# A change to a kernel

A Trainium2 kernel in Tile. Each change is traced through the code before it is run; then its result is given, and at the end why.

## The inputs

From the reference program:

~~~python
D_MODEL = 1024
BATCH = 1
SEQ = 256
DEPTH = 2
HEAD_DIM = 64
SWA_HEADS = 8
SWA_KV_HEADS = 2
SWA_WINDOW = 128
SWA_BLOCK = SWA_WINDOW
RWKV_HEADS = 8
RWKV_DIM = RWKV_HEADS * HEAD_DIM
RWKV_W_LORA = 64
RWKV_A_LORA = 64
RWKV_G_LORA = 128
RWKV_GN_EPS = 64e-5
NSA_HEADS = 16
NSA_KV_HEADS = 4
CMP_LEN = 32
CMP_STRIDE = 16
CMP_HIDDEN = 256
SEL_LEN = 64
N_SEL = 8
NSA_WINDOW = 256
NSA_QBLOCK = 64
N_BRANCH = 3
D_FF = 2816
CONV_WIDTH = 3
NORM_EPS = 1e-6
N_EVEN = (DEPTH + 1) // 2
N_ODD = DEPTH // 2
SWA_Q_COLS = SWA_HEADS * HEAD_DIM
SWA_KV_COLS = SWA_KV_HEADS * HEAD_DIM
SWA_COLS = SWA_Q_COLS + 2 * SWA_KV_COLS
RWKV_SPLITS = (RWKV_DIM, RWKV_DIM, RWKV_DIM, RWKV_W_LORA, RWKV_A_LORA, RWKV_G_LORA)
RWKV_COLS = sum(RWKV_SPLITS)
HY_COLS = SWA_COLS + RWKV_COLS
HY_OUT = SWA_Q_COLS + RWKV_DIM
NSA_KV_COLS = NSA_KV_HEADS * HEAD_DIM
NSA_SPLITS = (NSA_HEADS * HEAD_DIM,) + (NSA_KV_COLS,) * 6 + (NSA_HEADS * N_BRANCH,)
NSA_COLS = sum(NSA_SPLITS)
N_MIXERS = 2
def setup_inputs(seed=0):
    out = dict(first_inputs(seed))
    for name, value in second_inputs(seed + 1).items():
        if name != "x":
            out[name + "_2"] = value
    return out
def setup_inputs(seed=0):
    import zlib
    import numpy as np
    out = dict(_drawn_inputs(seed))
    spreads = {}
    factors = {'swa_sinks': 2.867,
     'rwkv_ln_b': 5.994,
     'nsa_cmp_pos_k': 8.0,
     'ffn_conv_b': 6.701,
     'b_mod_2': 2.996,
     'ssd_conv_b_2': 8.0,
     'ssd_d_2': 8.0,
     'ssd_norm_g_2': 4.263,
     'mla_q_norm_g_2': 8.0,
     'mla_kv_norm_g_2': 8.0,
     'mla_w_uq_2': 2.71,
     'mla_q_head_g_2': 8.0,
     'mla_k_head_g_2': 8.0}
    for name, (base, spread) in spreads.items():
        noise = np.random.default_rng([zlib.crc32(name.encode()), seed]).standard_normal(out[name].shape)
        drawn = base * np.exp(spread * noise) if base else spread * noise
        out[name] = jnp.asarray(drawn.astype(out[name].dtype))
    for name, factor in factors.items():
        out[name] = (out[name] * factor).astype(out[name].dtype)
    return out
~~~

## The kernel

This version passes the check below. Parts that the changes do not touch are left out, as marked.

~~~python
import math
from contextlib import ExitStack
import numpy as np
import concourse.bass as bass
import concourse.tile as tile
from concourse import mybir
F32 = mybir.dt.float32
F32R = mybir.dt.float32r
I32 = mybir.dt.int32
AF = mybir.ActivationFunctionType
ALU = mybir.AluOpType
AX = mybir.AxisListType
PSUM = bass.MemoryType.PSUM
D_MODEL = 1024
T = 256
NC8 = 8
D_FF = 2816
EPS = 1e-6
NEG = -1.0e30
NRAW, NHL, K4, RW = 3, 2, 13, 10
class CB:
    def __init__(self):
        self.parts, self.off, self.n = [], {}, 0
    def add(self, name, a):
        a = np.asarray(a, np.float32).reshape(128, -1)
        self.off[name] = (self.n, a.shape[1])
        self.parts.append(a)
        self.n += a.shape[1]
# ... lines 29 to 33 left out
    same = (p // 64) == (j // 64)
# ... lines 35 to 71 left out
class Net:
    def __init__(self, ctx, tc, ins):
        self.tc = tc
        self.nc = tc.nc
        self.ins = ins
        self.cp = ctx.enter_context(tc.tile_pool(name="const", bufs=1))
        self.wp = ctx.enter_context(tc.tile_pool(name="weights", bufs=1))
        self.ap = ctx.enter_context(tc.tile_pool(name="acts", bufs=1))
        self.pp = ctx.enter_context(tc.tile_pool(name="psum", bufs=1, space=PSUM))
        self.dp = ctx.enter_context(tc.tile_pool(name="scratch", bufs=1, space=bass.MemoryType.DRAM))
        self.n = 0
        self.cols = {}
        self.consts()
    def uid(self, s):
        self.n += 1
        return f"{s}_{self.n}"
    def mm_ps(self):
        return self.pp.tile([128, 512], F32, name=self.uid("mm"), tag="mm", bufs=4)
    def acc_ps(self):
        return self.pp.tile([128, 512], F32, name=self.uid("ac"), tag="acc", bufs=4)
    def t(self, shape, name, dt=F32):
        n = int(np.prod(shape[1:]))
        tag, bufs = next((f"t{m}", b) for m, b in ((16, 24), (64, 12), (128, 8), (256, 12), (257, 2)) if n <= m)
        if n > 128 and n <= 256:
            tag = "k1"
        return self.ap.tile(list(shape), dt, name=self.uid(name), tag=tag, bufs=bufs)
    def k1(self, shape=(128, 256), dt=F32):
        return self.ap.tile(list(shape), dt, name=self.uid("k1"), tag="k1", bufs=12)
    def k2(self, shape=(128, 512)):
        return self.ap.tile(list(shape), F32, name=self.uid("k2"), tag="k2", bufs=5)
    def k4(self, shape=(128, 1024), dt=F32):
        return self.ap.tile(list(shape), dt, name=self.uid("k4"), tag="k4", bufs=K4)
    def rw(self, shape=(128, 1024)):
        return self.ap.tile(list(shape), F32, name=self.uid("rw"), tag="rw", bufs=RW)
    def consts(self):
        nc = self.nc
        cb = make_consts()
        self.cb = cb
        ct = self.cp.tile([128, cb.n], F32, name="constt")
        nc.sync.dma_start(ct, self.ins["const"])
        self.const = lambda n: ct[:, cb.off[n][0]:cb.off[n][0] + cb.off[n][1]]
        self.ident = self.const("ident")
        self.ones = self.cp.tile([128, 128], F32, name="ones")
        nc.vector.memset(self.ones, 1.0)
        self.mhalf = self.cp.tile([128, 64], F32, name="mhalf")
        nc.gpsimd.memset(self.mhalf, -0.5)
        self.hsel = []
        for h in range(2):
            s = self.cp.tile([128, 128], F32, name=f"hsel{h}")
            nc.vector.memset(s, 0.0)
            hs = slice(h * 64, h * 64 + 64)
            nc.vector.tensor_copy(s[hs, h * 64:h * 64 + 64], self.const("istk")[hs])
            self.hsel.append(s)
        self.sinks = self.cp.tile([128, 8], F32, name="sinks")
        if "swa_sinks" in self.ins:
            nc.sync.dma_start(self.sinks, self.ins["swa_sinks"].to_broadcast([128, 8]))
    def load_cols(self, items):
# ... lines 129 to 143 left out
        for name, ap, n in items:
            self.cols[name] = self.cp.tile([128, n], F32, name="col_" + name)
# ... lines 146 to 153 left out
    def weights(self, parts, n, shape, eng=None):
        nc = self.nc
        raw = self.wp.tile([128, n], F32, name=self.uid("raw"), tag="raw", bufs=NRAW)
        rv = shape(raw)
        for view, ap in parts:
            nc.sync.dma_start(view(rv), ap)
        hi = self.wp.tile([128, n], F32R, name=self.uid("hi"), tag="hi", bufs=NHL)
        lo = self.wp.tile([128, n], F32R, name=self.uid("lo"), tag="lo", bufs=NHL)
# ... lines 162 to 166 left out
        return shape(hi), shape(lo)
    def wchunk(self, W, k0, nk, c0, nc_):
        ap = W[k0 * 128:(k0 + nk) * 128, c0:c0 + nc_].rearrange("(k p) c -> p k c", p=128)
        return self.weights([(lambda v: v, ap)], nk * nc_, lambda x: x.rearrange("p (k c) -> p k c", k=nk))
    def mm3(self, out, wh, wl, ah, al, start, stop, **kw):
        nc = self.nc
        nc.tensor.matmul(out, wh, ah, start=start, stop=False, **kw)
        nc.tensor.matmul(out, wh, al, start=False, stop=False, **kw)
        nc.tensor.matmul(out, wl, ah, start=False, stop=stop, **kw)
    def split(self, src, hi, lo, eng="pool"):
        nc = self.nc
        nc.scalar.copy(hi, src)
        (nc.gpsimd if eng == "pool" else nc.vector).tensor_sub(lo, src, hi.bitcast(F32))
    def hl(self, n):
        m = max(1, n // 4)
        per = n // m
        if per == 2:
            a = self.k4([128, 2, 2, 256], F32R)
            return [a[:, 0, j] for j in range(2)], [a[:, 1, j] for j in range(2)]
        out = []
        for _ in range(2):
            ts_ = [self.k4([128, per, 256], F32R) for _ in range(m)]
            out.append([ts_[j // per][:, j % per] for j in range(n)])
        return out
    def rstd_bc(self, srcs, D=1024, eps=EPS):
        nc = self.nc
        acc = self.k1()
        for i, s in enumerate(srcs):
            if i == 0:
                nc.scalar.activation(acc, s, AF.Square)
            else:
                sq = self.k1()
                nc.scalar.activation(sq, s, AF.Square)
                nc.vector.tensor_add(acc, acc, sq)
        ps = self.mm_ps()
        for tt in range(2):
            nc.tensor.matmul(ps[:, tt * 128:(tt + 1) * 128], acc[:, tt * 128:(tt + 1) * 128], self.ones,
                             start=True, stop=True)
        v = self.t([128, 2], "rs2")
        nc.vector.tensor_scalar(v, ps[:, 0:256:128], 1.0 / D, eps, op0=ALU.mult, op1=ALU.add)
        r = self.t([128, 2], "rs2b")
        nc.gpsimd.tensor_tensor(r, v, self.mhalf[:, :2], op=ALU.pow)
        bc = self.mm_ps()
        for tt in range(2):
            nc.tensor.matmul(bc[:, tt * 128:(tt + 1) * 128], r[:, tt:tt + 1].to_broadcast([128, 128]), self.ident,
                             start=True, stop=True)
        rb = self.k1()
        nc.scalar.copy(rb, bc[:, :256])
        return rb
    def prenorm(self, x, g, tag="h"):
        nc = self.nc
        rb = self.rstd_bc([x[:, c, :] for c in range(8)])
        hh, hl = self.hl(8)
        for c in range(8):
            h = self.k1()
            nc.vector.scalar_tensor_tensor(h, x[:, c, :], g[:, c:c + 1], rb, op0=ALU.mult, op1=ALU.mult)
            self.split(h, hh[c], hl[c], "pool" if c % 2 else "dve")
        return hh, hl
    def postnorm_add(self, x, srcs, g):
        nc = self.nc
        rb = self.rstd_bc(srcs)
        for c in range(8):
            m = self.k1()
            nc.vector.scalar_tensor_tensor(m, srcs[c], g[:, c:c + 1], rb, op0=ALU.mult, op1=ALU.mult)
            (nc.gpsimd if c % 2 else nc.vector).tensor_add(x[:, c, :], x[:, c, :], m)
    def ffn(self, hh, hl, Wa, Wb, Wd, elem):
        nc = self.nc
        acc = [self.acc_ps() for _ in range(4)]
        nfc = D_FF // 128
        ng = nfc // 2
        ups = {}
        def up(g):
            ga = self.wchunk(Wa, 0, 8, g * 256, 256)
            gb = self.wchunk(Wb, 0, 8, g * 256, 256)
            ah, al = self.hl(2)
            for j in range(2):
                ps = []
                for (wh, wl) in (ga, gb):
                    p = self.mm_ps()
                    for k in range(8):
                        c = slice(j * 128, (j + 1) * 128)
                        self.mm3(p[:, :256], wh[:, k, c], wl[:, k, c], hh[k], hl[k], k == 0, k == 7)
                    ps.append(p)
                o = self.k1()
                elem(2 * g + j, ps[0][:, :256], ps[1][:, :256], o)
                self.split(o, ah[j], al[j], "pool")
            ups[g] = (ah, al)
        def down(g, last=False):
            wh, wl = self.wchunk(Wd, g * 2, 2, 0, 1024)
            ah, al = ups.pop(g)
            order = [(j, m) for m in range(8) for j in range(2)] if last else [(j, m) for j in range(2) for m in range(8)]
            for j, m in order:
                c = slice(m * 128, (m + 1) * 128)
                first = g == 0 and j == 0
                self.mm3(acc[m // 2][:, (m % 2) * 256:(m % 2) * 256 + 256], wh[:, j, c], wl[:, j, c],
                         ah[j], al[j], first and m % 2 == 0, g == ng - 1 and j == 1,
                         skip_group_check=True)
        for g in range(ng):
            up(g)
            if g:
                down(g - 1)
        down(ng - 1, True)
        return [acc[m // 2][:, (m % 2) * 256:(m % 2) * 256 + 256] for m in range(8)]
    def conv_ffn(self, x, layer):
        nc, ins = self.nc, self.ins
        cw = [self.cols[f"convw{layer}{i}"] for i in range(3)]
        cb = self.cols[f"convb{layer}"]
        hh, hl = self.prenorm(x, self.cols["ffn_pre"][:, layer * 8:layer * 8 + 8])
        W = ins["ffn_w_up"][layer]
        def elem(j, pa, pb, o):
            c = self.k1()
            nc.scalar.activation(c, pa, AF.Identity, bias=cb[:, j:j + 1], scale=cw[2][:, j:j + 1])
            nc.vector.scalar_tensor_tensor(c[:, 2:], pa[:, :254], cw[0][:, j:j + 1], c[:, 2:], op0=ALU.mult, op1=ALU.add)
            nc.vector.scalar_tensor_tensor(c[:, 1:], pa[:, :255], cw[1][:, j:j + 1], c[:, 1:], op0=ALU.mult, op1=ALU.add)
            gl = self.k1()
            nc.scalar.activation(gl, c, AF.Gelu_apprx_tanh)
            nc.vector.tensor_mul(o, gl, pb)
        m = self.ffn(hh, hl, W[:, :D_FF], W[:, D_FF:], ins["ffn_w_down"][layer], elem)
        self.postnorm_add(x, m, self.cols["ffn_post"][:, layer * 8:layer * 8 + 8])
    def load_x(self, src):
        nc = self.nc
        x = self.ap.tile([128, 8, 256], F32, name="xres", tag="xres", bufs=1)
        for tt in range(2):
            st = self.k4()
            nc.sync.dma_start(st, src[tt * 128:(tt + 1) * 128, :])
            for q in range(2):
                ps = self.mm_ps()
                for c in range(4):
                    nc.tensor.transpose(ps[:, c * 128:(c + 1) * 128], st[:, (q * 4 + c) * 128:(q * 4 + c + 1) * 128], self.ident)
                nc.scalar.copy(x[:, q * 4:q * 4 + 4, tt * 128:(tt + 1) * 128], ps.rearrange("p (c t) -> p c t", c=4))
        return x
    def store_x(self, x, dst):
        nc = self.nc
        for tt in range(2):
            st = self.k4()
            for q in range(2):
                ps = self.mm_ps()
                for c in range(4):
                    nc.tensor.transpose(ps[:, c * 128:(c + 1) * 128], x[:, q * 4 + c, tt * 128:(tt + 1) * 128], self.ident)
                nc.scalar.copy(st[:, q * 512:(q + 1) * 512], ps)
            nc.sync.dma_start(dst[tt * 128:(tt + 1) * 128, :], st)
    def all_cols(self):
        ins = self.ins
        f = lambda nm, r: ins[nm].rearrange(r + " -> (" + r + ")")
        it = [("mix_pre", f("mix_pre_g", "l d"), 16), ("mu", f("rwkv_mu", "l d"), 14)]
        for nm in ("w0", "a0", "k_k", "k_a", "ln_g", "ln_b"):
            it.append((nm, f("rwkv_" + nm, "l d"), 4))
        it.append(("r_k", f("rwkv_r_k", "l h d"), 4))
        for nm in ("mix_post", "ffn_pre", "ffn_post"):
            it.append((nm, f(nm + "_g", "l d"), 16))
        for l in range(2):
            it += [(f"convw{l}{i}", ins["ffn_conv_w"][l, i], 22) for i in range(3)]
            it.append((f"convb{l}", ins["ffn_conv_b"][l], 22))
        it.append(("norm_g", f("norm_g_2", "l s d"), 48))
        it += [(f"bmod{l}", ins["b_mod_2"][l], 72) for l in range(2)]
        it += [(f"ssd_cw{i}", ins["ssd_conv_w_2"][0, i], 32) for i in range(5)]
        it += [("ssd_cb", ins["ssd_conv_b_2"][0], 32), ("ssd_ng", ins["ssd_norm_g_2"][0], 16),
               ("mla_qg", ins["mla_q_norm_g_2"][0], 3), ("mla_kg", ins["mla_kv_norm_g_2"][0], 2)]
        self.load_cols(it)
        self.cond(ins["c_2"][0])
        self.ssd_cols()
    def hybrid(self, x, layer=0):
        nc, ins, col = self.nc, self.ins, self.cols
        C = self.const
        W = ins["hy_w_in"][0]
        hh, hl = self.prenorm(x, col["mix_pre"][:, layer * 8:layer * 8 + 8])
        def fm(wh, wl, c):
            p = self.mm_ps()
            for k in range(8):
                self.mm3(p[:, :256], wh[:, k, c], wl[:, k, c], hh[k], hl[k], k == 0, k == 7)
            return p[:, :256]
        zt = {}
        def mixed(j, p):
            z = self.t([128, 257], "zpad")
            nc.gpsimd.memset(z[:, 0:1], 0.0)
            nc.scalar.copy(z[:, 1:257], p)
            d = self.k1()
            nc.gpsimd.tensor_sub(d, z[:, 0:256], z[:, 1:257])
            return z, d
# ... lines 346 to 355 left out
        nc.scalar.activation(sg, sg, AF.Tanh, scale=0.5)
# ... lines 357 to 376 left out
        ps = [self.acc_ps() for _ in range(4)]
        for hf in range(2):
# ... lines 379 to 389 left out
        wh, wl = self.wchunk(W, 0, 8, 512, 256)
# ... lines 391 to 412 left out
        self.postnorm_add(x, m, col["mix_post"][:, layer * 8:layer * 8 + 8])
    def swa_rows(self, W, k0, v):
        if k0 >= 4:
            return [(v, W[k0 * 128:(k0 + 2) * 128, :].rearrange("(k p) c -> p k c", p=128))]
        out = []
        for half in range(2):
            r0 = half * 256 + k0 * 64
            out.append((v[half * 64:(half + 1) * 64], W[r0:r0 + 128, :].rearrange("(k d) c -> d k c", d=64)))
        return out
    def out_proj(self, oh, ol, W, rows, nk=8):
        acc = [self.acc_ps() for _ in range(4)]
        for k0 in range(0, nk, 2):
            n = 2048
            raw = self.wp.tile([128, n], F32, name=self.uid("raw"), tag="raw", bufs=NRAW)
# ... lines 427 to 437 left out
    def split_w(self, raw, n, shape):
        nc = self.nc
        hi = self.wp.tile([128, n], F32R, name=self.uid("hi"), tag="hi", bufs=NHL)
        lo = self.wp.tile([128, n], F32R, name=self.uid("lo"), tag="lo", bufs=NHL)
        for a in range(0, n, 1024):
            b = min(n, a + 1024)
            nc.scalar.copy(hi[:, a:b], raw[:, a:b])
            nc.vector.tensor_sub(lo[:, a:b], raw[:, a:b], hi[:, a:b].bitcast(F32))
        return shape(hi), shape(lo)
    def wpairs(self, W, k0, nk, c0):
        nc = self.nc
        n = nk * 512
        raw = self.wp.tile([128, n], F32, name=self.uid("raw"), tag="raw", bufs=NRAW)
        nc.sync.dma_start(raw.rearrange("p (k c) -> p k c", k=nk),
                          W[k0 * 128:(k0 + nk) * 128, c0:c0 + 512].rearrange("(k p) c -> p k c", p=128))
        hi = self.wp.tile([128, n], F32R, name=self.uid("hi"), tag="hi", bufs=NHL)
        lo = self.wp.tile([128, n], F32R, name=self.uid("lo"), tag="lo", bufs=NHL)
# ... lines 455 to 514 left out
        nc, C, col = self.nc, self.const, self.cols
        blk = C("blk")
# ... lines 517 to 564 left out
        nc.scalar.activation(wi, cum, AF.Exp, scale=-1.0)
# ... lines 566 to 575 left out
    def rwkv_heads(self, g, rt, kt, kap, bt, vT, cum, bon, g2, sg, out):
        nc, C, col, ident = self.nc, self.const, self.cols, self.ident
        blk, istk = C("blk"), C("istk")
        cs = (2 * g, 2 * g + 1)
# ... lines 580 to 602 left out
        dsc = self.dp.tile([64, 256], F32, name=self.uid("dsc"), tag="dsc", bufs=2)
# ... lines 604 to 621 left out
        msc = self.dp.tile([64, 256], F32, name=self.uid("msc"), tag="msc", bufs=2)
# ... lines 623 to 673 left out
        Z = self.rw([128, 2, 4, 128])
# ... lines 675 to 688 left out
        FH = self.rw([128, 2, 4, 128])
# ... lines 690 to 702 left out
        S = self.rw([128, 4, 4, 64])
        Sb = self.rw([128, 4, 2, 128])
        nc.gpsimd.memset(Sb, 0.0)
        sv = S.rearrange("p q (c h) i -> p q c h i", h=2)
# ... lines 707 to 764 left out
    def lane_ap(t, b):
        return t[b * 8:b * 8 + 8].rearrange("m (i j) -> i m j", i=16)
    def tok_major(self, parts, hh, hl, n):
        ps = [self.acc_ps() for _ in range(2)]
        for tt in range(2):
            ts_ = slice(tt * 128, (tt + 1) * 128)
            for k0, wh, wl in parts:
                for k in range(wh.shape[1]):
                    a = k0 + k
                    o = ps[tt][:, :n]
                    self.nc.tensor.matmul(o, hh[a][:, ts_], wh[:, k], start=a == 0, stop=False)
                    self.nc.tensor.matmul(o, hh[a][:, ts_], wl[:, k], start=False, stop=False)
                    self.nc.tensor.matmul(o, hl[a][:, ts_], wh[:, k], start=False, stop=a == 7)
        return ps
    def nsa(self, x, layer=1):
        nc, ins, col = self.nc, self.ins, self.cols
        C = self.const
        W = ins["nsa_w_in"][0]
        hh, hl = self.prenorm(x, col["mix_pre"][:, layer * 8:layer * 8 + 8])
        def fm(wh, wl, j):
            p = self.mm_ps()
            c = slice(j * 128, (j + 1) * 128)
            for k in range(8):
                self.mm3(p[:, :256], wh[:, k, c], wl[:, k, c], hh[k], hl[k], k == 0, k == 7)
            return p[:, :256]
# ... lines 790 to 855 left out
        self.postnorm_add(x, m, col["mix_post"][:, layer * 8:layer * 8 + 8])
    def nsa_rows(self, W, k0, v):
        pp, r0 = k0 // 4, k0 % 4
        out = []
        for half in range(2):
            a = (8 * pp + 4 * half + r0) * 64
            out.append((v[half * 64:(half + 1) * 64], W[a:a + 128, :].rearrange("(k d) c -> d k c", d=64)))
        return out
    def compress(self, cmp_):
        nc, ins = self.nc, self.ins
        kcz = self.k1([128, 2, 2, 64])
        nc.gpsimd.memset(kcz, 0.0)
        VC = [self.k1([128, 128]) for _ in range(2)]
        for v in VC:
            nc.gpsimd.memset(v, 0.0)
        for i, nm in enumerate("kv"):
# ... lines 872 to 878 left out
            X = self.k4([128, 16, 4, 16])
# ... lines 880 to 889 left out
            for b in range(2):
                raw = self.wp.tile([128, 2048], F32, name=self.uid("raw"), tag="raw", bufs=NRAW)
# ... lines 892 to 925 left out
        bias = C("cmpb").rearrange("p (q h c) -> p q h c", q=2, c=15)[:, qb]
# ... lines 927 to 1012 left out
    def cond(self, c_ap):
        nc = self.nc
        self.load_cols([("cvec", c_ap, 8)])
        c = self.cols["cvec"]
        th = self.t([128, 8], "cth")
        nc.scalar.activation(th, c, AF.Tanh, scale=0.5)
        nc.vector.tensor_scalar(th, th, 0.5, 0.5, op0=ALU.mult, op1=ALU.add)
        self.cnd = self.cp.tile([128, 8], F32, name="cond")
        nc.vector.tensor_mul(self.cnd, c, th)
        self.mod = [self.cp.tile([128, 72], F32, name=f"mod{i}") for i in range(2)]
    def mod_block(self, layer, blk):
        nc, ins = self.nc, self.ins
        W = ins["w_mod_2"][layer]
        acc = self.k4()
        for k0 in range(0, 8, 2):
            raw = self.wp.tile([128, 2048], F32, name=self.uid("raw"), tag="raw", bufs=NRAW)
            rv = raw.rearrange("p (k c) -> p k c", k=2)
            nc.sync.dma_start(rv, W[k0 * 128:(k0 + 2) * 128, blk * 1024:(blk + 1) * 1024].rearrange("(k p) c -> p k c", p=128))
            for k in range(2):
                cs = self.cnd[:, k0 + k:k0 + k + 1]
                if k0 + k == 0:
                    nc.scalar.mul(acc, rv[:, k, :], cs)
                else:
                    nc.vector.scalar_tensor_tensor(acc, rv[:, k, :], cs, acc, op0=ALU.mult, op1=ALU.add)
        for hf in range(2):
            p = self.mm_ps()
            for i in range(4):
                j = hf * 4 + i
                nc.tensor.matmul(p[:, i * 128:(i + 1) * 128], acc[:, j * 128:(j + 1) * 128], self.ones, start=True, stop=True)
            a = blk * 8 + hf * 4
            nc.vector.tensor_add(self.mod[layer][:, a:a + 4], p[:, 0:512:128], self.cols[f"bmod{layer}"][:, a:a + 4])
    def modulate(self, x, layer, sub):
        nc = self.nc
        mod = self.mod[layer]
        sh = mod[:, sub * 24:sub * 24 + 8]
        sc = mod[:, sub * 24 + 8:sub * 24 + 16]
        gs = self.t([128, 8], "gs")
        gi = (layer * 3 + sub) * 8
        nc.vector.scalar_tensor_tensor(gs, sc, 1.0, self.cols["norm_g"][:, gi:gi + 8], op0=ALU.add, op1=ALU.mult)
        rb = self.rstd_bc([x[:, c, :] for c in range(8)])
        hh, hl = self.hl(8)
        for c in range(8):
            h = self.k1()
            nc.vector.scalar_tensor_tensor(h, x[:, c, :], gs[:, c:c + 1], rb, op0=ALU.mult, op1=ALU.mult)
            nc.vector.tensor_scalar(h, h, sh[:, c:c + 1], None, op0=ALU.add)
            self.split(h, hh[c], hl[c], "pool" if c % 2 else "dve")
        return hh, hl
    def gated_add(self, x, srcs, layer, sub, w):
        nc = self.nc
        g = self.t([128, 8], "gcol")
        a = sub * 24 + 16
        nc.vector.tensor_scalar(g, self.mod[layer][:, a:a + 8], w, None, op0=ALU.mult)
        for c in range(8):
            nc.vector.scalar_tensor_tensor(x[:, c, :], srcs[c], g[:, c:c + 1], x[:, c, :], op0=ALU.mult, op1=ALU.add)
    def swiglu(self, x, layer, i):
        nc, ins = self.nc, self.ins
        sub = 2 * i
        hh, hl = self.modulate(x, layer, sub)
        def elem(j, pa, pb, o):
            s = self.k1()
            nc.scalar.activation(s, pa, AF.Silu)
            nc.vector.tensor_mul(o, s, pb)
        m = self.ffn(hh, hl, ins["ffn_w_gate_2"][layer, i], ins["ffn_w_up_2"][layer, i], ins["ffn_w_down_2"][layer, i], elem)
        self.gated_add(x, m, layer, sub, 0.5)
    def ssd(self, x, layer=0):
        nc, ins, col = self.nc, self.ins, self.cols
        C = self.const
        W = ins["ssd_w_in_2"][0]
        Wo = ins["ssd_w_out_2"][0]
        hh, hl = self.modulate(x, layer, 1)
        def fm(wh, wl, c):
            p = self.mm_ps()
            for k in range(8):
                self.mm3(p[:, :256], wh[:, k, c], wl[:, k, c], hh[k], hl[k], k == 0, k == 7)
            return p[:, :256]
        wh, wl = self.wchunk(W, 0, 8, 6208 - 128, 128)
# ... lines 1089 to 1093 left out
        bias, alog = self.dtcols[:, 0:1], self.dtcols[:, 1:2]
# ... lines 1095 to 1118 left out
        scr = self.dp.tile([64, 256], F32, name="cumscr", tag="cumscr", bufs=1)
        nc.sync.dma_start(scr, cu[hs])
        acc = [self.acc_ps() for _ in range(4)]
        cw, cb = self.cw_half, self.cb_half
        def conv(p, j, out):
            c = self.k1()
            w = lambda i: cw[:, i, j:j + 1]
            nc.scalar.activation(c, p, AF.Identity, bias=cb[:, j:j + 1], scale=w(2))
            stt = nc.vector.scalar_tensor_tensor
            stt(c[:, 1:], p[:, :255], w(1), c[:, 1:], op0=ALU.mult, op1=ALU.add)
            stt(c[:, 2:], p[:, :254], w(0), c[:, 2:], op0=ALU.mult, op1=ALU.add)
            stt(c[:, :255], p[:, 1:], w(3), c[:, :255], op0=ALU.mult, op1=ALU.add)
            stt(c[:, :254], p[:, 2:], w(4), c[:, :254], op0=ALU.mult, op1=ALU.add)
            th = self.k1()
            nc.scalar.activation(th, c, AF.Tanh)
            stt(out, th, 1.0, c, op0=ALU.add, op1=ALU.mult)
        st = {}
        def proj(g):
            parts = []
            raw = self.wp.tile([128, 2048], F32, name=self.uid("raw"), tag="raw", bufs=NRAW)
# ... lines 1139 to 1157 left out
        def quad(g):
# ... lines 1159 to 1172 left out
            for ub in range(2):
# ... lines 1174 to 1181 left out
                E = self.rw([128, 4, 2, 128])
# ... lines 1183 to 1192 left out
                M = self.rw([128, 4, 2, 128])
# ... lines 1194 to 1202 left out
            for i in range(2):
# ... lines 1204 to 1209 left out
                j = 2 * g + i
                nc.vector.scalar_tensor_tensor(y[:, i, :], bc[:, 2 + i, :], self.dcol[:, j:j + 1], p, op0=ALU.mult, op1=ALU.add)
                nc.vector.scalar_tensor_tensor(y[:, i, :], y[:, i, :], 0.5, sz[:, i, :], op0=ALU.mult, op1=ALU.mult)
            rb = self.rstd_bc([y[:, i, :] for i in range(2)], D=256)
            ah, al = self.hl(2)
            for i in range(2):
                j = 2 * g + i
                nc.vector.scalar_tensor_tensor(y[:, i, :], y[:, i, :], col["ssd_ng"][:, j:j + 1], rb, op0=ALU.mult, op1=ALU.mult)
                self.split(y[:, i, :], ah[i], al[i])
            st["o", g] = (ah, al)
        def outp(g, last):
            wh, wl = self.wchunk(Wo, g * 2, 2, 0, 1024)
            ah, al = st.pop(("o", g))
            order = [(j, m) for m in range(8) for j in range(2)] if last else [(j, m) for j in range(2) for m in range(8)]
            for j, m in order:
                c = slice(m * 128, (m + 1) * 128)
                self.mm3(acc[m // 2][:, (m % 2) * 256:(m % 2) * 256 + 256], wh[:, j, c], wl[:, j, c], ah[j], al[j],
                         g == 0 and j == 0 and m % 2 == 0, last and j == 1, skip_group_check=True)
# ... lines 1228 to 1238 left out
    def ssd_cols(self):
        nc, ins, col = self.nc, self.ins, self.cols
        self.ones256 = self.cp.tile([128, 256], F32, name="ones256")
        nc.gpsimd.memset(self.ones256, 1.0)
        self.cw_half = self.cp.tile([128, 5, 32], F32, name="cwh")
        self.cb_half = self.cp.tile([128, 32], F32, name="cbh")
        for i in range(5):
            nc.vector.tensor_scalar(self.cw_half[:, i, :], col[f"ssd_cw{i}"], 0.5, None, op0=ALU.mult)
        nc.vector.tensor_scalar(self.cb_half, col["ssd_cb"], 0.5, None, op0=ALU.mult)
        self.dtcols = self.cp.tile([128, 2], F32, name="dtcols")
        nc.sync.dma_start(self.dtcols[64:128, 0:1], ins["ssd_dt_bias_2"][0].rearrange("a (h o) -> (a h) o", o=1))
        nc.sync.dma_start(self.dtcols[64:128, 1:2], ins["ssd_a_log_2"][0].rearrange("a (h o) -> (a h) o", o=1))
        self.dcol = self.cp.tile([128, 16], F32, name="dcol")
        d = ins["ssd_d_2"]
        for h in range(2):
            nc.sync.dma_start(self.dcol[h * 64:h * 64 + 64, :], bass.AP(tensor=d.tensor, offset=d.offset + h, ap=[[0, 64], [2, 16]]))
    def rope_tables(self, positions):
# ... lines 1256 to 1260 left out
        sc = self.cp.tile([128, 2, 2, 16], F32, name="sincos")
# ... lines 1262 to 1283 left out
    def mla(self, x, layer=1):
        nc, ins, col = self.nc, self.ins, self.cols
        W = ins["mla_w_in_2"][0]
        hh, hl = self.modulate(x, layer, 1)
        pq = [self.acc_ps() for _ in range(2)]
        pk = [self.acc_ps() for _ in range(2)]
        for k0, nk in ((0, 3), (3, 3), (6, 2)):
# ... lines 1291 to 1314 left out
        sv = ss.rearrange("p (t i) -> p t i", i=2)
# ... lines 1316 to 1337 left out
        self.rope_tables(ins["positions_2"])
        def up(Wu, i0, n, c0, cn, tt, wh, wl):
            p = self.mm_ps()
            ts_ = slice(tt * 128, (tt + 1) * 128)
            for k in range(n):
                o = p[:, :cn]
                nc.tensor.matmul(o, lh[i0 + k][:, ts_], wh[:, k, c0:c0 + cn], start=k == 0, stop=False)
                nc.tensor.matmul(o, lh[i0 + k][:, ts_], wl[:, k, c0:c0 + cn], start=False, stop=False)
                nc.tensor.matmul(o, ll[i0 + k][:, ts_], wh[:, k, c0:c0 + cn], start=False, stop=k == n - 1)
            return p[:, :cn]
# ... lines 1348 to 1436 left out
        self.gated_add(x, m, layer, 1, 1.0)
    def rope(self, o1, o2, x1, x2, cs, sn, shape):
        nc = self.nc
        n = shape[1] * shape[2]
        t = [self.t([128, 64], "ropet")[:, :n].rearrange("p (a b) -> p a b", a=shape[1]) for _ in range(4)]
        nc.vector.tensor_tensor(t[0], x1, cs, op=ALU.mult)
        nc.vector.tensor_tensor(t[1], x2, sn, op=ALU.mult)
        nc.vector.tensor_tensor(o1, t[0], t[1], op=ALU.subtract)
        nc.vector.tensor_tensor(t[2], x2, cs, op=ALU.mult)
        nc.vector.tensor_tensor(t[3], x1, sn, op=ALU.mult)
        nc.vector.tensor_tensor(o2, t[2], t[3], op=ALU.add)
_INS = ['x', 'mix_pre_g', 'mix_post_g', 'ffn_pre_g', 'ffn_post_g', 'hy_w_in', 'hy_w_out', 'swa_sinks', 'rwkv_mu',
# ... lines 1449 to 1455 left out
def body(tc, ins, out):
    with ExitStack() as ctx:
# ... lines 1458 to 1460 left out
        n.hybrid(x, 0)
        n.conv_ffn(x, 0)
        n.nsa(x, 1)
        n.conv_ffn(x, 1)
        for i in range(2):
            for b in range(9):
                n.mod_block(i, b)
            n.swiglu(x, i, 0)
            if i == 0:
                n.ssd(x, 0)
            else:
                n.mla(x, 1)
            n.swiglu(x, i, 1)
        n.store_x(x, out[0])
def kernel(**inputs):
    import concourse.bacc as bacc
    from concourse.bass_utils import run_bass_kernel_spmd
    nc = bacc.Bacc("TRN2", target_bir_lowering=False, num_devices=1)
    arrays, ins = {}, {}
    consts = np.concatenate(make_consts().parts, 1)
    for name in _INS + ["const"]:
        a = np.ascontiguousarray(consts if name == "const" else inputs[name])
        arrays[f"in_{name}_dram"] = a
        ins[name] = nc.dram_tensor(f"in_{name}_dram", a.shape, mybir.dt.from_np(a.dtype), kind="ExternalInput").ap()
    out = nc.dram_tensor("out_0_dram", (1, T, D_MODEL), F32, kind="ExternalOutput").ap()
    with tile.TileContext(nc) as tc:
        body(tc, ins, out)
    r = run_bass_kernel_spmd(nc, [arrays], core_ids=[0])
    return r.results[0]["out_0_dram"]
~~~

## The check

Each version is built for the chip and then run in the instruction-level simulator with its race detector on. The run must end, and the outputs must be finite and agree with the reference within bounds. A version can fail by a data race, a semaphore race, a deadlock, NaN or inf, wrong values, a read of memory that it has not written, or a refusal by the build. The simulator fills memory that was never written with NaN and refuses most reads of bytes that still belong to an earlier tile. Tile gives a tile its slot at its first write; tiles of one tag take their slots in the order in which the code first writes them, while other ready work may be reordered; a deadlock over slots is found when the kernel is built.

## Change 1, to the kernel above

~~~diff
--- before.py
+++ after.py
@@ -80,6 +80,7 @@
         self.pp = ctx.enter_context(tc.tile_pool(name="psum", bufs=1, space=PSUM))
         self.dp = ctx.enter_context(tc.tile_pool(name="scratch", bufs=1, space=bass.MemoryType.DRAM))
         self.n = 0
+        self.bg, self.bg_rate = [], 0
         self.cols = {}
         self.consts()
     def uid(self, s):
@@ -101,6 +102,8 @@
         return self.ap.tile(list(shape), F32, name=self.uid("k2"), tag="k2", bufs=5)
     def k4(self, shape=(128, 1024), dt=F32):
         return self.ap.tile(list(shape), dt, name=self.uid("k4"), tag="k4", bufs=K4)
+    def u4(self, n):
+        return self.ap.tile([128, 4, n], F32R, name=self.uid("u4"), tag="k4", bufs=K4)
     def rw(self, shape=(128, 1024)):
         return self.ap.tile(list(shape), F32, name=self.uid("rw"), tag="rw", bufs=RW)
     def consts(self):
@@ -188,7 +191,7 @@
             ts_ = [self.k4([128, per, 256], F32R) for _ in range(m)]
             out.append([ts_[j // per][:, j % per] for j in range(n)])
         return out
-    def rstd_bc(self, srcs, D=1024, eps=EPS):
+    def rstd(self, srcs, D=1024, eps=EPS):
         nc = self.nc
         acc = self.k1()
         for i, s in enumerate(srcs):
@@ -198,7 +201,7 @@
                 sq = self.k1()
                 nc.scalar.activation(sq, s, AF.Square)
                 nc.vector.tensor_add(acc, acc, sq)
-        ps = self.mm_ps()
+        ps = self.acc_ps()
         for tt in range(2):
             nc.tensor.matmul(ps[:, tt * 128:(tt + 1) * 128], acc[:, tt * 128:(tt + 1) * 128], self.ones,
                              start=True, stop=True)
@@ -206,74 +209,125 @@
         nc.vector.tensor_scalar(v, ps[:, 0:256:128], 1.0 / D, eps, op0=ALU.mult, op1=ALU.add)
         r = self.t([128, 2], "rs2b")
         nc.gpsimd.tensor_tensor(r, v, self.mhalf[:, :2], op=ALU.pow)
-        bc = self.mm_ps()
+        return r
+    def rstd_bc(self, srcs, D=1024, eps=EPS):
+        nc = self.nc
+        r = self.rstd(srcs, D, eps)
+        bc = self.acc_ps()
         for tt in range(2):
             nc.tensor.matmul(bc[:, tt * 128:(tt + 1) * 128], r[:, tt:tt + 1].to_broadcast([128, 128]), self.ident,
                              start=True, stop=True)
         rb = self.k1()
         nc.scalar.copy(rb, bc[:, :256])
-        return rb
-    def prenorm(self, x, g, tag="h"):
-        nc = self.nc
-        rb = self.rstd_bc([x[:, c, :] for c in range(8)])
+        return rb, r
+    def pre_u(self, x, g, shift=None):
+        nc = self.nc
+        n = 258 if shift is not None else 256
+        tiles = [[self.u4(n) for _ in range(2)] for _ in range(2)]
+        uh = [tiles[0][c // 4][:, c % 4] for c in range(8)]
+        ul = [tiles[1][c // 4][:, c % 4] for c in range(8)]
+        for c in range(8):
+            h, l = uh[c][:, :256], ul[c][:, :256]
+            nc.scalar.mul(h, x[:, c, :], g[:, c:c + 1])
+            nc.vector.scalar_tensor_tensor(l, x[:, c, :], g[:, c:c + 1], h.bitcast(F32), op0=ALU.mult, op1=ALU.subtract)
+        if shift is not None:
+            for b in range(2):
+                sv = shift[:, b * 4:b * 4 + 4].rearrange("p (c o) -> p c o", o=1).to_broadcast([128, 4, 2])
+                h, l = tiles[0][b][:, :, 256:258], tiles[1][b][:, :, 256:258]
+                nc.gpsimd.tensor_copy(h, sv)
+                nc.gpsimd.tensor_tensor(l, sv, h.bitcast(F32), op=ALU.subtract)
+        return uh, ul
+    def pre_h(self, x, g, rb, shift=None):
+        nc = self.nc
         hh, hl = self.hl(8)
         for c in range(8):
             h = self.k1()
             nc.vector.scalar_tensor_tensor(h, x[:, c, :], g[:, c:c + 1], rb, op0=ALU.mult, op1=ALU.mult)
+            if shift is not None:
+                nc.vector.tensor_scalar(h, h, shift[:, c:c + 1], None, op0=ALU.add)
             self.split(h, hh[c], hl[c], "pool" if c % 2 else "dve")
         return hh, hl
+    def prenorm(self, x, g):
+        rb, _ = self.rstd_bc([x[:, c, :] for c in range(8)])
+        return self.pre_h(x, g, rb)
     def postnorm_add(self, x, srcs, g):
         nc = self.nc
-        rb = self.rstd_bc(srcs)
+        rb, _ = self.rstd_bc(srcs)
         for c in range(8):
             m = self.k1()
             nc.vector.scalar_tensor_tensor(m, srcs[c], g[:, c:c + 1], rb, op0=ALU.mult, op1=ALU.mult)
             (nc.gpsimd if c % 2 else nc.vector).tensor_add(x[:, c, :], x[:, c, :], m)
-    def ffn(self, hh, hl, Wa, Wb, Wd, elem):
-        nc = self.nc
-        acc = [self.acc_ps() for _ in range(4)]
-        nfc = D_FF // 128
-        ng = nfc // 2
+    def ffn(self, x, g, shift, Wa, Wb, Wd, elem):
+        nc = self.nc
+        ng = D_FF // 256
         ups = {}
-        def up(g):
-            ga = self.wchunk(Wa, 0, 8, g * 256, 256)
-            gb = self.wchunk(Wb, 0, 8, g * 256, 256)
+        uh, ul = self.pre_u(x, g, shift)
+        nu = 258 if shift is not None else 256
+        h = []
+        def tile_mms(p, w, j, ah, al, n):
+            for k in range(8):
+                c = slice(j * 128, (j + 1) * 128)
+                self.mm3(p[:, :n], w[0][:, k, c], w[1][:, k, c], ah[k], al[k], k == 0, k == 7)
+        def up(g_):
+            ws = [self.wchunk(W, 0, 8, g_ * 256, 256) for W in (Wa, Wb)]
             ah, al = self.hl(2)
+            if g_ == 0:
+                ps = [[self.mm_ps() for _ in range(2)] for _ in range(2)]
+                for k in range(8):
+                    for j in range(2):
+                        for i in range(2):
+                            c = slice(j * 128, (j + 1) * 128)
+                            self.mm3(ps[j][i][:, :nu], ws[i][0][:, k, c], ws[i][1][:, k, c], uh[k], ul[k], k == 0, k == 7)
+                rb, _ = self.rstd_bc([x[:, c, :] for c in range(8)])
             for j in range(2):
-                ps = []
-                for (wh, wl) in (ga, gb):
-                    p = self.mm_ps()
-                    for k in range(8):
-                        c = slice(j * 128, (j + 1) * 128)
-                        self.mm3(p[:, :256], wh[:, k, c], wl[:, k, c], hh[k], hl[k], k == 0, k == 7)
-                    ps.append(p)
                 o = self.k1()
-                elem(2 * g + j, ps[0][:, :256], ps[1][:, :256], o)
+                if g_ == 0:
+                    s = None
+                    if shift is not None:
+                        s = self.t([128, 2], "ffs")
+                        for i in range(2):
+                            nc.vector.tensor_copy(s[:, i:i + 1], ps[j][i][:, 256:257])
+                    elem(j, ps[j][0][:, :256], ps[j][1][:, :256], o, (rb, s))
+                else:
+                    pj = [self.mm_ps() for _ in range(2)]
+                    for i in range(2):
+                        tile_mms(pj[i], ws[i], j, h[0], h[1], 256)
+                    elem(2 * g_ + j, pj[0][:, :256], pj[1][:, :256], o, None)
                 self.split(o, ah[j], al[j], "pool")
-            ups[g] = (ah, al)
-        def down(g, last=False):
-            wh, wl = self.wchunk(Wd, g * 2, 2, 0, 1024)
-            ah, al = ups.pop(g)
+            if g_ == 0:
+                h.extend(self.pre_h(x, g, rb, shift))
+            ups[g_] = (ah, al)
+        def down(g_, last=False):
+            wh, wl = self.wchunk(Wd, g_ * 2, 2, 0, 1024)
+            ah, al = ups.pop(g_)
             order = [(j, m) for m in range(8) for j in range(2)] if last else [(j, m) for j in range(2) for m in range(8)]
             for j, m in order:
                 c = slice(m * 128, (m + 1) * 128)
-                first = g == 0 and j == 0
+                first = g_ == 0 and j == 0
                 self.mm3(acc[m // 2][:, (m % 2) * 256:(m % 2) * 256 + 256], wh[:, j, c], wl[:, j, c],
-                         ah[j], al[j], first and m % 2 == 0, g == ng - 1 and j == 1,
+                         ah[j], al[j], first and m % 2 == 0, g_ == ng - 1 and j == 1,
                          skip_group_check=True)
-        for g in range(ng):
-            up(g)
-            if g:
-                down(g - 1)
+        up(0)
+        up(1)
+        acc = [self.acc_ps() for _ in range(4)]
+        down(0)
+        self.background()
+        for g_ in range(2, ng):
+            up(g_)
+            down(g_ - 1)
+            self.background()
         down(ng - 1, True)
         return [acc[m // 2][:, (m % 2) * 256:(m % 2) * 256 + 256] for m in range(8)]
     def conv_ffn(self, x, layer):
         nc, ins = self.nc, self.ins
         cw = [self.cols[f"convw{layer}{i}"] for i in range(3)]
         cb = self.cols[f"convb{layer}"]
-        hh, hl = self.prenorm(x, self.cols["ffn_pre"][:, layer * 8:layer * 8 + 8])
         W = ins["ffn_w_up"][layer]
-        def elem(j, pa, pb, o):
+        def elem(j, pa, pb, o, scale):
+            if scale is not None:
+                t = self.k1()
+                nc.vector.tensor_mul(t, scale[0], pa)
+                pa = t
             c = self.k1()
             nc.scalar.activation(c, pa, AF.Identity, bias=cb[:, j:j + 1], scale=cw[2][:, j:j + 1])
             nc.vector.scalar_tensor_tensor(c[:, 2:], pa[:, :254], cw[0][:, j:j + 1], c[:, 2:], op0=ALU.mult, op1=ALU.add)
@@ -281,8 +335,18 @@
             gl = self.k1()
             nc.scalar.activation(gl, c, AF.Gelu_apprx_tanh)
             nc.vector.tensor_mul(o, gl, pb)
-        m = self.ffn(hh, hl, W[:, :D_FF], W[:, D_FF:], ins["ffn_w_down"][layer], elem)
+            if scale is not None:
+                nc.vector.tensor_mul(o, o, scale[0])
+        m = self.ffn(x, self.cols["ffn_pre"][:, layer * 8:layer * 8 + 8], None, W[:, :D_FF], W[:, D_FF:],
+                     ins["ffn_w_down"][layer], elem)
         self.postnorm_add(x, m, self.cols["ffn_post"][:, layer * 8:layer * 8 + 8])
+    def background(self):
+        for _ in range(self.bg_rate):
+            if self.bg:
+                self.bg.pop(0)()
+    def finish_background(self, n=0):
+        while len(self.bg) > n:
+            self.bg.pop(0)()
     def load_x(self, src):
         nc = self.nc
         x = self.ap.tile([128, 8, 256], F32, name="xres", tag="xres", bufs=1)
@@ -1020,43 +1084,43 @@
         self.cnd = self.cp.tile([128, 8], F32, name="cond")
         nc.vector.tensor_mul(self.cnd, c, th)
         self.mod = [self.cp.tile([128, 72], F32, name=f"mod{i}") for i in range(2)]
-    def mod_block(self, layer, blk):
-        nc, ins = self.nc, self.ins
-        W = ins["w_mod_2"][layer]
-        acc = self.k4()
-        for k0 in range(0, 8, 2):
-            raw = self.wp.tile([128, 2048], F32, name=self.uid("raw"), tag="raw", bufs=NRAW)
-            rv = raw.rearrange("p (k c) -> p k c", k=2)
-            nc.sync.dma_start(rv, W[k0 * 128:(k0 + 2) * 128, blk * 1024:(blk + 1) * 1024].rearrange("(k p) c -> p k c", p=128))
-            for k in range(2):
-                cs = self.cnd[:, k0 + k:k0 + k + 1]
-                if k0 + k == 0:
-                    nc.scalar.mul(acc, rv[:, k, :], cs)
-                else:
-                    nc.vector.scalar_tensor_tensor(acc, rv[:, k, :], cs, acc, op0=ALU.mult, op1=ALU.add)
-        for hf in range(2):
-            p = self.mm_ps()
-            for i in range(4):
-                j = hf * 4 + i
-                nc.tensor.matmul(p[:, i * 128:(i + 1) * 128], acc[:, j * 128:(j + 1) * 128], self.ones, start=True, stop=True)
-            a = blk * 8 + hf * 4
-            nc.vector.tensor_add(self.mod[layer][:, a:a + 4], p[:, 0:512:128], self.cols[f"bmod{layer}"][:, a:a + 4])
-    def modulate(self, x, layer, sub):
-        nc = self.nc
+    def queue_mod(self, layer):
+        nc = self.nc
+        W = self.ins["w_mod_2"][layer]
+        st = {}
+        def part(blk, k):
+            raw = self.rw()
+            nc.sync.dma_start(raw, W[k * 128:(k + 1) * 128, blk * 1024:(blk + 1) * 1024])
+            cs = self.cnd[:, k:k + 1]
+            if k == 0:
+                st[0] = self.rw()
+                nc.scalar.mul(st[0], raw, cs)
+            else:
+                nc.vector.scalar_tensor_tensor(st[0], raw, cs, st[0], op0=ALU.mult, op1=ALU.add)
+        def total(blk):
+            acc = st[0]
+            for hf in range(2):
+                p = self.mm_ps()
+                for i in range(4):
+                    j = hf * 4 + i
+                    nc.tensor.matmul(p[:, i * 128:(i + 1) * 128], acc[:, j * 128:(j + 1) * 128], self.ones, start=True, stop=True)
+                a = blk * 8 + hf * 4
+                nc.vector.tensor_add(self.mod[layer][:, a:a + 4], p[:, 0:512:128], self.cols[f"bmod{layer}"][:, a:a + 4])
+        for blk in range(9):
+            for k in range(8):
+                self.bg.append(lambda blk=blk, k=k: part(blk, k))
+            self.bg.append(lambda blk=blk: total(blk))
+    def mod_cols(self, layer, sub):
         mod = self.mod[layer]
-        sh = mod[:, sub * 24:sub * 24 + 8]
-        sc = mod[:, sub * 24 + 8:sub * 24 + 16]
         gs = self.t([128, 8], "gs")
         gi = (layer * 3 + sub) * 8
-        nc.vector.scalar_tensor_tensor(gs, sc, 1.0, self.cols["norm_g"][:, gi:gi + 8], op0=ALU.add, op1=ALU.mult)
-        rb = self.rstd_bc([x[:, c, :] for c in range(8)])
-        hh, hl = self.hl(8)
-        for c in range(8):
-            h = self.k1()
-            nc.vector.scalar_tensor_tensor(h, x[:, c, :], gs[:, c:c + 1], rb, op0=ALU.mult, op1=ALU.mult)
-            nc.vector.tensor_scalar(h, h, sh[:, c:c + 1], None, op0=ALU.add)
-            self.split(h, hh[c], hl[c], "pool" if c % 2 else "dve")
-        return hh, hl
+        self.nc.vector.scalar_tensor_tensor(gs, mod[:, sub * 24 + 8:sub * 24 + 16], 1.0, self.cols["norm_g"][:, gi:gi + 8],
+                                            op0=ALU.add, op1=ALU.mult)
+        return gs, mod[:, sub * 24:sub * 24 + 8]
+    def modulate(self, x, layer, sub):
+        gs, sh = self.mod_cols(layer, sub)
+        rb, _ = self.rstd_bc([x[:, c, :] for c in range(8)])
+        return self.pre_h(x, gs, rb, sh)
     def gated_add(self, x, srcs, layer, sub, w):
         nc = self.nc
         g = self.t([128, 8], "gcol")
@@ -1067,12 +1131,21 @@
     def swiglu(self, x, layer, i):
         nc, ins = self.nc, self.ins
         sub = 2 * i
-        hh, hl = self.modulate(x, layer, sub)
-        def elem(j, pa, pb, o):
+        gs, sh = self.mod_cols(layer, sub)
+        def elem(j, pa, pb, o, scale):
             s = self.k1()
-            nc.scalar.activation(s, pa, AF.Silu)
-            nc.vector.tensor_mul(o, s, pb)
-        m = self.ffn(hh, hl, ins["ffn_w_gate_2"][layer, i], ins["ffn_w_up_2"][layer, i], ins["ffn_w_down_2"][layer, i], elem)
+            if scale is None:
+                nc.scalar.activation(s, pa, AF.Silu)
+                nc.vector.tensor_mul(o, s, pb)
+            else:
+                rb, sc = scale
+                t = self.k1()
+                nc.vector.tensor_mul(t, rb, pa)
+                nc.scalar.activation(s, t, AF.Silu, bias=sc[:, 0:1])
+                t = self.k1()
+                nc.vector.tensor_mul(t, rb, pb)
+                nc.vector.scalar_tensor_tensor(o, t, sc[:, 1:2], s, op0=ALU.add, op1=ALU.mult)
+        m = self.ffn(x, gs, sh, ins["ffn_w_gate_2"][layer, i], ins["ffn_w_up_2"][layer, i], ins["ffn_w_down_2"][layer, i], elem)
         self.gated_add(x, m, layer, sub, 0.5)
     def ssd(self, x, layer=0):
         nc, ins, col = self.nc, self.ins, self.cols
@@ -1122,7 +1195,7 @@
         cw, cb = self.cw_half, self.cb_half
         def conv(p, j, out):
             c = self.k1()
-            w = lambda i: cw[:, i, j:j + 1]
+            w = lambda i: cw[i][:, j:j + 1]
             nc.scalar.activation(c, p, AF.Identity, bias=cb[:, j:j + 1], scale=w(2))
             stt = nc.vector.scalar_tensor_tensor
             stt(c[:, 1:], p[:, :255], w(1), c[:, 1:], op0=ALU.mult, op1=ALU.add)
@@ -1210,7 +1283,7 @@
                 j = 2 * g + i
                 nc.vector.scalar_tensor_tensor(y[:, i, :], bc[:, 2 + i, :], self.dcol[:, j:j + 1], p, op0=ALU.mult, op1=ALU.add)
                 nc.vector.scalar_tensor_tensor(y[:, i, :], y[:, i, :], 0.5, sz[:, i, :], op0=ALU.mult, op1=ALU.mult)
-            rb = self.rstd_bc([y[:, i, :] for i in range(2)], D=256)
+            rb, _ = self.rstd_bc([y[:, i, :] for i in range(2)], D=256)
             ah, al = self.hl(2)
             for i in range(2):
                 j = 2 * g + i
@@ -1240,11 +1313,10 @@
         nc, ins, col = self.nc, self.ins, self.cols
         self.ones256 = self.cp.tile([128, 256], F32, name="ones256")
         nc.gpsimd.memset(self.ones256, 1.0)
-        self.cw_half = self.cp.tile([128, 5, 32], F32, name="cwh")
-        self.cb_half = self.cp.tile([128, 32], F32, name="cbh")
-        for i in range(5):
-            nc.vector.tensor_scalar(self.cw_half[:, i, :], col[f"ssd_cw{i}"], 0.5, None, op0=ALU.mult)
-        nc.vector.tensor_scalar(self.cb_half, col["ssd_cb"], 0.5, None, op0=ALU.mult)
+        self.cw_half = [col[f"ssd_cw{i}"] for i in range(5)]
+        self.cb_half = col["ssd_cb"]
+        for t in self.cw_half + [self.cb_half]:
+            nc.vector.tensor_scalar(t, t, 0.5, None, op0=ALU.mult)
         self.dtcols = self.cp.tile([128, 2], F32, name="dtcols")
         nc.sync.dma_start(self.dtcols[64:128, 0:1], ins["ssd_dt_bias_2"][0].rearrange("a (h o) -> (a h) o", o=1))
         nc.sync.dma_start(self.dtcols[64:128, 1:2], ins["ssd_a_log_2"][0].rearrange("a (h o) -> (a h) o", o=1))
@@ -1458,19 +1530,21 @@
         n = Net(ctx, tc, ins)
         x = n.load_x(ins["x"][0])
         n.all_cols()
+        n.queue_mod(0)
         n.hybrid(x, 0)
+        n.bg_rate = 4
         n.conv_ffn(x, 0)
         n.nsa(x, 1)
         n.conv_ffn(x, 1)
-        for i in range(2):
-            for b in range(9):
-                n.mod_block(i, b)
-            n.swiglu(x, i, 0)
-            if i == 0:
-                n.ssd(x, 0)
-            else:
-                n.mla(x, 1)
-            n.swiglu(x, i, 1)
+        n.finish_background()
+        n.queue_mod(1)
+        n.swiglu(x, 0, 0)
+        n.ssd(x, 0)
+        n.swiglu(x, 0, 1)
+        n.finish_background()
+        n.swiglu(x, 1, 0)
+        n.mla(x, 1)
+        n.swiglu(x, 1, 1)
         n.store_x(x, out[0])
 def kernel(**inputs):
     import concourse.bacc as bacc
~~~

### Trace

1. The diff, hunk by hunk.
 - `Net.__init__` gains `self.bg, self.bg_rate`.
 - `u4(n)` is a new F32R tile of `[128, 4, n]` in tag `k4` (13 slots).
 - `rstd_bc` is divided into `rstd` and `rstd_bc`. Both PSUM tiles move from tag `mm` to tag `acc` (4 slots each), and the return becomes `rb, r`.
 - `pre_u`, `pre_h`, `prenorm` and `postnorm_add` are new or rewritten.
 - `ffn` takes `x, g, shift`. Group 0 multiplies unnormalised `uh, ul` at 258 or 256 columns, and `acc` is created after `up(1)`.
 - `conv_ffn` and `swiglu` get an `elem` with a `scale` argument.
 - `background` and `finish_background` are new. `mod_block` becomes `queue_mod`, which uses tag `rw`, and `modulate` is divided.
 - `conv` uses `cw[i][:, j:j + 1]`; `ssd_cols` halves the column tiles in place.
 - `quad` unpacks `rb, _`.
 - `body` is reordered around the queue.

2. Space of `u4`. With n = 258 a tile takes 4 * 258 * 4 = 4128 bytes against 4096, and the tag is sized to its largest tile. Growth is 13 * 32 = 416 bytes. `cwh` (5 * 32 * 4 = 640) and `cbh` (128) are gone, which frees 768 bytes. The net change is a saving, so no space refusal arises.

3. Slots of `k4` in `ffn`. `pre_u` takes 4, `hl(2)` with `per == 2` takes 1, and `pre_h` calls `hl(8)` for 4 more, so 9 are live. `up(1)` adds 1, making 10. The `u4` tiles end with group 0. A middle trip holds 4 + 2, so 13 slots are enough.

4. PSUM in `up(0)`. `ps = [[self.mm_ps() for _ in range(2)] for _ in range(2)]` fills all four `mm` slots, held until `elem`. Could `rstd_bc` inside `up(0)` then starve? It asks for `self.acc_ps()` twice, not `mm`. At that moment the `acc` tiles of this `ffn` are neither created nor written, because `acc = [self.acc_ps() for _ in range(4)]` stands after `up(1)`. The prior owners belong to finished residual updates. The request is satisfiable here, if the code got that far.

5. Operands of group 0. The 258-column output takes 258 * 4 = 1032 bytes, within one 2 KiB bank. Column 256 carries W times shift, copied by `nc.vector.tensor_copy(s[:, i:i + 1], ps[j][i][:, 256:257])`. `nc.vector.tensor_mul(t, rb, pa)` has one PSUM input, and so does `tensor_mul(o, gl, pb)`. The Trainium skill's PSUM page allows one PSUM tensor input to a VectorE instruction. The GpSimd copies in `pre_u` touch only SBUF. Both columns 256 and 257 are written before the matmuls read them.

6. Arithmetic of group 0. `rb` holds one factor per token, identical on all partitions, so it commutes with the product over channels. In `conv_ffn`, `pa` is scaled before the causal taps, and `pb` is scaled at the end by `nc.vector.tensor_mul(o, o, scale[0])`. In `swiglu`, the gate becomes Silu(rb * pa + s0) and the other factor rb * pb + s1. Both equal the old forms.

7. The residual update after `conv_ffn`. The lines are:
 `return [acc[m // 2][:, (m % 2) * 256:(m % 2) * 256 + 256] for m in range(8)]`
 `self.postnorm_add(x, m, ...)`
 `rb, _ = self.rstd_bc(srcs)`
 `nc.vector.scalar_tensor_tensor(m, srcs[c], g[:, c:c + 1], rb, ...)`
 The eight `srcs` are views of four PSUM tiles, and these occupy all four `acc` slots. Question: which slot does `ps = self.acc_ps()` in `rstd` get?
 - The squares read `srcs[0]` to `srcs[7]` into `k1` tiles. These are not the last readers.
 - `ps` is the fifth tile of a tag with `bufs=4`. Its first write, the matmul against `self.ones`, needs one of the four tiles to be released.
 - The earliest, `acc[0]`, has its last readers at c = 0 and c = 1 of the `postnorm_add` loop. Those instructions read `rb`.
 - `rb` is copied from `bc`, `bc` is multiplied from `r`, `r` comes from `v`, and `v` is read from `ps`.
 So `ps` waits for `acc[0]`, `acc[0]` waits for the loop, and the loop waits for `ps`. The other three tiles are likewise read in that loop at c = 2 to 7. Before the change `ps` and `bc` came from tag `mm`, whose slots were free by then. Reordering ready work cannot help, since every member of the cycle but `ps`'s wait for a slot is a data dependency.

8. Can any route avoid the cycle? `bufs=4` in `acc_ps` and `bufs=4` in `mm_ps` fill the eight banks, so no spare exists. The views are passed directly, with no copy to SBUF between `ffn` and `postnorm_add`. Layer 0 of `conv_ffn` reaches this after `hybrid`. `hybrid` also calls `postnorm_add`; `out_proj` allocates four `acc` tiles, but its return line is left out, so nothing rests on it.

9. `ssd`. `acc` is written by `outp(0, ...)` and kept to the end, while `quad` calls `self.rstd_bc(..., D=256)`. The call order is in left-out lines. A quad after the first `outp` would be a second instance of the same shortage, with all four accumulators open. That stays possible rather than settled.

10. `queue_mod`. Each block has 8 parts and one total, so 9 blocks make 81 closures. `part` takes a `rw` raw tile and, at k = 0, the sum tile; at most a few of 10 slots are live. `total` takes `mm` after the group's readers are issued. `n.finish_background()` precedes `n.swiglu(x, 0, 0)`, and another precedes layer 1, so `self.mod` is written before `mod_cols` reads it. This is sound.

11. `ssd_cols`. Halving in place acts on each `ssd_cw{i}` and `ssd_cb` once, and `conv` reads the halved tiles under the new names. The values are those of before. Whether a left-out line indexes `cw_half` the old way cannot be seen.

12. Weighing. Step 7 is certain on every schedule and lies in printed lines; it is a cycle over PSUM slots that the build should find before anything is simulated. Step 9 would be of the same kind. Nothing printed points to an earlier refusal, a race or a wrong value. The forecast is a deadlock over tag `acc`, met at the latest at the first `conv_ffn`.

Verdict before the run: it deadlocks (chance of passing: 3 in 100).

### Result

The version deadlocked.

~~~text
DeadlockException: Deadlock detected!
Tile hi_564_2894 (needed by I-2896, InstTensorCopy from kernel.py::168) is waiting for a slot of tag 'hi' of pool 'weights' (bufs=2); all of that tag's slots are held by hi_520_2680, hi_523_2688.
Tile ac_502_2622 (needed by I-2623, InstMatmult from kernel.py::206) is waiting for a slot of tag 'acc' of pool 'psum' (bufs=4); all of that tag's slots are held by ac_478_2369, ac_479_2370, ac_480_2371, ac_481_2372.
Tile raw_592_3102 (needed by I-3103, InstDMACopy from kernel.py::162) is waiting for a slot of tag 'raw' of pool 'weights' (bufs=3); all of that tag's slots are held by raw_563_2892, raw_566_2900, raw_584_3033.
Tile rw_1571_9923 (needed by I-9924, InstActivation from kernel.py::1097) is waiting for a slot of tag 'rw' of pool 'acts' (bufs=10); all of that tag's slots are held by rw_1270_7679, rw_1321_8102, rw_1372_8525, rw_1443_9141, rw_1570_9921, rw_588_3091, rw_639_3514, rw_690_3937, rw_741_4360, rw_812_4976.
If the tiles on a line above must be live at the same time, raise bufs= for their tag or give some of them another tag.
  line 1560, in kernel: with tile.TileContext(nc) as tc:
~~~

## Trying a fix

Step 7 found this cycle. `ac_502_2622`, needed by I-2623 in `rstd`, waits while `ac_478` to `ac_481` fill `acc`; these are likely `out_proj`'s accumulators in `hybrid`. Every `rstd_bc` call needs tag `mm` except the one in `up(0)`, where `mm` is full.

~~~diff
--- before.py
+++ after.py
@@ -192,5 +192,5 @@
             out.append([ts_[j // per][:, j % per] for j in range(n)])
         return out
-    def rstd(self, srcs, D=1024, eps=EPS):
+    def rstd(self, srcs, D=1024, eps=EPS, alloc=None):
         nc = self.nc
         acc = self.k1()
@@ -202,5 +202,5 @@
                 nc.scalar.activation(sq, s, AF.Square)
                 nc.vector.tensor_add(acc, acc, sq)
-        ps = self.acc_ps()
+        ps = (alloc or self.mm_ps)()
         for tt in range(2):
             nc.tensor.matmul(ps[:, tt * 128:(tt + 1) * 128], acc[:, tt * 128:(tt + 1) * 128], self.ones,
@@ -211,8 +211,8 @@
         nc.gpsimd.tensor_tensor(r, v, self.mhalf[:, :2], op=ALU.pow)
         return r
-    def rstd_bc(self, srcs, D=1024, eps=EPS):
-        nc = self.nc
-        r = self.rstd(srcs, D, eps)
-        bc = self.acc_ps()
+    def rstd_bc(self, srcs, D=1024, eps=EPS, alloc=None):
+        nc = self.nc
+        r = self.rstd(srcs, D, eps, alloc)
+        bc = (alloc or self.mm_ps)()
         for tt in range(2):
             nc.tensor.matmul(bc[:, tt * 128:(tt + 1) * 128], r[:, tt:tt + 1].to_broadcast([128, 128]), self.ident,
@@ -279,5 +279,5 @@
                             c = slice(j * 128, (j + 1) * 128)
                             self.mm3(ps[j][i][:, :nu], ws[i][0][:, k, c], ws[i][1][:, k, c], uh[k], ul[k], k == 0, k == 7)
-                rb, _ = self.rstd_bc([x[:, c, :] for c in range(8)])
+                rb, _ = self.rstd_bc([x[:, c, :] for c in range(8)], alloc=self.acc_ps)
             for j in range(2):
                 o = self.k1()
~~~

`postnorm_add` and `quad` take `ps` and `bc` from `mm` again, as in the passing version, so open accumulators no longer block them. In `up(0)` the four `mm` tiles are full, while `acc` is free because this `ffn` writes its accumulators only later. The bank count stays eight. The remaining risk is a hidden fault: one `rw` sum tile of `queue_mod` stays live across `nsa` and `ssd`, whose demand on the ten slots is partly left out. Chance of passing: 83 in 100.

The patched version passed the check.

The pass confirms that the move of the temporaries removes the deadlock; it does not test the hunks singly, and the patched version was not run on a chip. The patch cures the fault for the check and keeps the early group. "Every `rstd_bc` call needs tag `mm`" is too wide: the printed code shows the need in `postnorm_add`. For `quad` it rests on left-out call order, and nothing printed requires it in `prenorm` or `modulate`. The numbers in the names bear out `out_proj`, though some of its lines are left out: the 20 names between `ac_481` and `ac_502` fit three weight tiles in each of its four passes and the eight `k1` tiles that `rstd` takes before `ps`.

## Why change 1 failed

The rule is in the check's text and in the message: a tile waits for a slot at its first write while all slots of its tag are held. A temporary that the last use of every one of those holders depends on can then never get a slot. Ways out are a slot that they do not hold, from a larger `bufs` or from another tag, a holder copied out first, or a first write of the temporary before theirs, as in `up(0)`; here the two tags already fill the eight banks, so a larger `bufs` for one has to take a bank from the other, and the patch uses the other tag. Before the change `ps` and `bc` came from `mm`, so four open accumulators in `acc` could not block them.

On a chip. The build stops while the instructions are being ordered, so no program exists and nothing reaches a chip.

The trace in hindsight. The forecast was right. Step 7 decided it, and its dependencies hold. It traced the cycle in `conv_ffn`; the names place it one call earlier, likely in `hybrid`, which step 8 left open because `out_proj` is partly left out. Step 10's few live `rw` tiles hold for a schedule that advances; the ten held in the message are likely backlog, and the patched version keeps `queue_mod` and passed. Step 9 rested on left-out call order. The patched version moves that demand to `mm` as well, so whether it alone would deadlock was not run.

To carry over. When a temporary tile moves to another tag, list for every caller the tiles that may hold that tag's slots at that point, inputs or not. If they can hold all of them, check whether the last use of each depends on the temporary.
